# A change to a kernel

A Trainium2 kernel in raw Bass. Each change is traced through the code before it is run; then its result is given, and at the end why.

## The inputs

From the reference program:

~~~python
D_MODEL = 1024
BATCH = 1
SEQ = 256
DEPTH = 2
HEAD_DIM = 64
FOX_HEADS = 4
NSA_HEADS = 6
NSA_KV_HEADS = 2
DSA_HEADS = 6
MIX_WIDTH = (FOX_HEADS + NSA_HEADS + DSA_HEADS) * HEAD_DIM
ROPE_THETA = 10000.0
Q_BLOCK = 128
NSA_Q_BLOCK = 64
CMP_LEN = 32
CMP_STRIDE = 16
CMP_HIDDEN = 2 * HEAD_DIM
SEL_BLOCK = 64
SEL_TOPN = 16
WINDOW = 512
IDX_HEADS = 4
IDX_DIM = 64
DSA_TOPK = 256
N_EXPERTS = 64
N_GROUPS = 8
TOPK_GROUPS = 4
MOE_TOPK = 8
EXPERT_DIM = 256
SHARED_DIM = 256
ROUTED_SCALE = 2.5
MOE_BLOCK = 256
ALPHA = (2 * DEPTH) ** 0.25
BETA = (8 * DEPTH) ** -0.25
LN_EPS = 1e-5
NEG = -1e30
FORCE = 1e6
N_IN = sum(width for _, width in SEGMENTS)
kernel_name = 'hybrid_fox_nsa_dsa_moe_deepnorm'
_drawn_inputs = setup_inputs
def setup_inputs(seed: int = 0) -> dict:
    key = jax.random.key(seed)
    ks = jax.random.split(key, 24)
    def nrm(k, shape, scale):
        return jax.random.normal(k, shape, jnp.float32) * scale
    L = DEPTH
    return {
        'x': nrm(ks[0], (BATCH, SEQ, D_MODEL), 1.0),
        'w_in': nrm(ks[1], (L, D_MODEL, N_IN), D_MODEL ** -0.5),
        'fox_forget_bias': 3.0 + nrm(ks[2], (L, FOX_HEADS), 0.5),
        'cmp_pos_k': nrm(ks[3], (L, CMP_LEN, HEAD_DIM), 0.1),
        'cmp_w1_k': nrm(ks[4], (L, CMP_LEN * HEAD_DIM, CMP_HIDDEN), (CMP_LEN * HEAD_DIM) ** -0.5),
        'cmp_w2_k': nrm(ks[5], (L, CMP_HIDDEN, HEAD_DIM), CMP_HIDDEN ** -0.5),
        'cmp_pos_v': nrm(ks[6], (L, CMP_LEN, HEAD_DIM), 0.1),
        'cmp_w1_v': nrm(ks[7], (L, CMP_LEN * HEAD_DIM, CMP_HIDDEN), (CMP_LEN * HEAD_DIM) ** -0.5),
        'cmp_w2_v': nrm(ks[8], (L, CMP_HIDDEN, HEAD_DIM), CMP_HIDDEN ** -0.5),
        'w_out': nrm(ks[9], (L, MIX_WIDTH, D_MODEL), MIX_WIDTH ** -0.5 * BETA),
        'ln1_g': 1.0 + nrm(ks[10], (L, D_MODEL), 0.01),
        'ln1_b': nrm(ks[11], (L, D_MODEL), 0.01),
        'w_router': nrm(ks[12], (L, D_MODEL, N_EXPERTS), D_MODEL ** -0.5),
        'b_router': nrm(ks[13], (L, N_EXPERTS), 0.01),
        'w_gate': nrm(ks[14], (L, N_EXPERTS, D_MODEL, EXPERT_DIM), D_MODEL ** -0.5),
        'w_up': nrm(ks[15], (L, N_EXPERTS, D_MODEL, EXPERT_DIM), D_MODEL ** -0.5),
        'w_down': nrm(ks[16], (L, N_EXPERTS, EXPERT_DIM, D_MODEL), EXPERT_DIM ** -0.5 * BETA),
        'ws_gate': nrm(ks[17], (L, D_MODEL, SHARED_DIM), D_MODEL ** -0.5),
        'ws_up': nrm(ks[18], (L, D_MODEL, SHARED_DIM), D_MODEL ** -0.5),
        'ws_down': nrm(ks[19], (L, SHARED_DIM, D_MODEL), SHARED_DIM ** -0.5 * BETA),
        'ln2_g': 1.0 + nrm(ks[20], (L, D_MODEL), 0.01),
        'ln2_b': nrm(ks[21], (L, D_MODEL), 0.01),
    }
def setup_inputs(seed=0):
    import zlib
    import numpy as np
    out = dict(_drawn_inputs(seed))
    spreads = {}
    factors = {'cmp_pos_k': 4.265}
    for name, (base, spread) in spreads.items():
        noise = np.random.default_rng([zlib.crc32(name.encode()), seed]).standard_normal(out[name].shape)
        drawn = base * np.exp(spread * noise) if base else spread * noise
        out[name] = jnp.asarray(drawn.astype(out[name].dtype))
    for name, factor in factors.items():
        out[name] = (out[name] * factor).astype(out[name].dtype)
    return out
~~~

## The kernel

This version passes the check below. Parts that the changes do not touch are left out, as marked.

~~~python
import numpy as np
import concourse.bass as bass
from concourse import mybir
from contextlib import ExitStack
F32 = mybir.dt.float32
F32R = mybir.dt.float32r
BF16 = mybir.dt.bfloat16
I32 = mybir.dt.int32
ALU = mybir.AluOpType
ACT = mybir.ActivationFunctionType
AX = mybir.AxisListType.X
P = 128
DEPTH, D, T = 2, 1024, 256
TT = T // P
KD = D // P
HD = 64
FOX, NSA, GRP, DSA, IDX = 4, 6, 2, 6, 4
REP = NSA // GRP
SCALE = HD ** -0.5
PIECE = 256
N_IN_PIECES, N_OUT_PIECES = 11, 4
CROWS = 32
FROWS = 32
RING = 5
STREAM = [("in", c) for c in range(7)] + [("cmp", 0), ("cmp", 1)] + [("in", c) for c in range(7, 11)] + [("out", n) for n in range(4)]
SPLIT_IN = [n for n, (what, c) in enumerate(STREAM) if what == "in" and c >= 2]
SPLIT_OUT = [n for n, (what, c) in enumerate(STREAM) if what == "out"]
SPLIT = SPLIT_IN + SPLIT_OUT
HI_RING = 4
# ... lines 30 to 33 left out
CMP_LEN, CMP_STRIDE = 32, 16
NC = (T - CMP_LEN) // CMP_STRIDE + 1
# ... lines 36 to 54 left out
ALPHA = (2 * DEPTH) ** 0.25
LN_EPS = 1e-5
NEG = -1e30
TAKEN = -3.0e38
# ... lines 59 to 65 stand in the diff
M_F, M_G, M_W = V_MISC, V_MISC + 4, V_MISC + 22
UNITS = ([("fox", 0, 0), ("fox", 1, 1)]
         + [(k, 2 + r, r) for r in range(REP) for k in ("slc", "win")]
         + [("dsa", 5 + i, i) for i in range(3)])
NU = len(UNITS)
TURNS = []
for _u, (_k, _o, _r) in enumerate(UNITS):
# ... lines 73 to 78 stand in the diff
        self.eng, self.sem, self.n = eng, sem, 0
    def mark(self, ins):
        self.n += 1
        ins.then_inc(self.sem, 1)
    def link(self, ins):
        self.mark(ins)
        self.eng.wait_ge(self.sem, self.n)
# ... lines 86 to 92 left out
def build(nc, x, x_t, first, pieces, rows, small, moe_w, ws, router, lnw, consts, out):
    ctx = ExitStack()
    with ctx:
        at = [(nc.sbuf_base + 63) // 64 * 64]
# ... lines 97 to 113 left out
        piece = [place(f"piece{s}", [P, KD, PIECE]) for s in range(RING)]
# ... lines 115 to 118 left out
        xT = place("xT", [P, KD, T])
# ... lines 120 to 144 left out
        hgelu = place("hgelu", [2 * CROWS, 3, P])
        hgT = place("hgT", [P, 2 * CROWS])
        kcT = place("kcT", [P, 16])
        vc_sb = place("vc_sb", [16, GRP, HD])
        pc = place("pc", [P, TT, REP * GRP, 16])
# ... lines 150 to 153 left out
        ident = place("ident", [P, P])
# ... lines 155 to 204 left out
        bank = [ctx.enter_context(nc.psum_tensor(f"bank{b}", [P, 512], F32))[:, :] for b in range(8)]
# ... lines 206 to 210 left out
        def at(s, n, layers_back=0):
            return s, n + (here[0] - layers_back) * per_layer[s]
# ... lines 213 to 216 left out
        piece_ld = [sem(f"piece_loaded{s}", 16 * len(range(s or RING, len(STREAM), RING))) for s in range(RING)]
# ... lines 218 to 222 left out
        proj = sem("projected", 2 * N_IN_PIECES)
        out_dve, out_act = sem("projection_rotated", 12), sem("projection_copied", 6)
        hq_dve, hq_act = sem("rotated_heads", 12), sem("plain_heads", 6)
        turned, turned_out = sem("heads_transposed", 2 * len(TURNED)), sem("heads_in_sbuf", 2 * len(TURNED))
# ... lines 227 to 230 left out
        fabs, fln, lf_ready, cum, c_ready = sem("fox_abs", 1), sem("fox_ln", 1), sem("fox_log_forget", 1), sem("fox_cumsum", 1), sem("fox_rows_ready", 2)
        blk_ready, hid, gelu_u, gelu_e, gelu_ready = sem("cmp_blocks", 2), sem("cmp_hidden", 1), sem("gelu_arg", 1), sem("gelu_exp", 1), sem("gelu_ready", 1)
        kv_ps, kv_sb = sem("cmp_kv", 1), sem("cmp_kv_sb", 2)
        sc_ps, sc_sub, sc_exp, pc_ready = sem("cmp_scores", 1), sem("cmp_shifted", 1), sem("cmp_exp", 1), sem("cmp_probs", 1)
        s_ready, m_ready, e_ready, p_ready = sem("scores", NU), sem("row_max", NU), sem("exps", NU), sem("probs", NU)
        pt_ps, pt_sb, pv, o_sb = sem("probs_turned", len(TURNS)), sem("probsT_ready", len(TURNS)), sem("values_added", len(TURNS)), sem("heads_out", KD)
# ... lines 237 to 239 left out
        pad_ready, hg_ps, hg_sb = sem("block_padding_zero", 1), sem("gelu_turned", 1), sem("geluT_ready", 1)
# ... lines 241 to 258 left out
        xhi_ready, xlo_ready = sem("x_hi_ready", 2), sem("x_lo_ready", 2)
        hi_ready, lo_dve, lo_pool = sem("piece_hi_ready", len(SPLIT)), sem("piece_lo_by_vector", len(LO_VECTOR)), sem("piece_lo_by_gpsimd", len(LO_POOL))
        heads_split = sem("heads_split", KD)
        def piece_count(n):
            return 16 * (n // RING + (n % RING > 0))
        def parts_ready(eng, n):
            if n in LO_VECTOR:
                eng.wait_ge(*at(lo_dve, LO_VECTOR.index(n) + 1))
            else:
                eng.wait_ge(*at(lo_pool, LO_POOL.index(n) + 1))
        def hi_free(eng, n):
            q = SPLIT.index(n)
            if q >= HI_RING:
                what, c = STREAM[SPLIT[q - HI_RING]]
                assert what == "in"
                eng.wait_ge(*at(proj, 2 * c + 2))
        def flat_piece(t):
            return t[:, :, :].rearrange("p k c -> p (k c)")
        def hi_slot(n):
            return (SPLIT.index(n) - SPLIT.index(SPLIT_OUT[0])) % HI_RING
# ... lines 279 to 287 stand in the diff
            if c in (4, 5):
                return hq_ready(c)
            return out_act, 2 * [2, 3, 6].index(c) + 1
# ... lines 291 to 301 left out
        def copy_xT(act, first, t, banks, layers_back=0):
            for g in range(2):
                act.wait_ge(*at(xt_ps, first + 2 * t + g + 1, layers_back))
                act.copy(xT[:, 4 * g:4 * g + 4, t * P:(t + 1) * P], banks[g].rearrange("p (k c) -> p k c", k=4)).then_inc(xt_sb, 1)
        def first_half(eng, layer, half):
            ks = slice(half * KD // 2, (half + 1) * KD // 2)
            return eng.dma_start(piece[0][:, ks, :], first[layer, half].rearrange("p (k c) -> p k c", k=KD // 2)).then_inc(first_piece[half], 16)
        with nc.Block() as block:
            @block.sync
            def _(sp):
                for layer in range(DEPTH):
# ... lines 313 to 320 left out
                    def load_piece(n):
                        if n >= RING:
                            what, m = STREAM[n - RING]
                            if what == "in":
                                sp.wait_ge(*at(proj, 2 * m + 2))
# ... lines 326 to 384 left out
                    with sp.If(more > 0):
# ... lines 386 to 391 left out
                        if layer + 1 < DEPTH:
                            for g in range(2):
                                load_first(layer + 1, 0, g)
                            for n in range(1, RING):
                                load_first(layer + 1, n).then_inc(piece_ld[n], 16)
                    with sp.Else():
                        if layer + 1 < DEPTH:
                            sp.wait_ge(*at(main.gat, 2 * PAIRS))
                            for n in (2, 3):
                                load_first(layer + 1, n).then_inc(piece_ld[n], 16)
# ... lines 402 to 404 left out
                            for n in (1, 4):
                                load_first(layer + 1, n).then_inc(piece_ld[n], 16)
# ... lines 407 to 415 left out
            def _(pe):
                for layer in range(DEPTH):
                    here[0] = layer
                    over, over_ld = overs[layer], over_lds[layer]
                    def three_products(out_, n, t, ks, opens=True):
                        cols = slice(t * P, (t + 1) * P)
                        hi, lo = hi_of(n), piece_lo[n % RING]
                        for k in ks:
                            pe.matmul(out_, x_hi[:, k, cols], hi[:, k, :], start=(k == 0 and opens), stop=False, skip_group_check=True)
# ... lines 425 to 451 stand in the diff
                            j = turns.index((c, t))
                            writer, count = hq_ready(c)
                            pe.wait_ge(*at(writer, count + t))
                            if j >= 2:
                                pe.wait_ge(*at(turned_out, j - 1))
                            b, src = bank[4 + j % 2], hq[:, (2 * c + t) % 4, :]
                            for q in range(1 if c == 3 else 2):
                                mm = pe.transpose(b[:, q * P:(q + 1) * P], src[:, q * P:(q + 1) * P], ident[:, :])
                            mm.then_inc(turned, 1)
# ... lines 461 to 467 left out
                    def index_dots(i):
                        if i == 0:
                            pe.wait_ge(*at(turned_out, 4))
# ... lines 471 to 481 left out
                    def cmp_hidden():
                        pe.wait_ge(*at(c_ready, 2))
                        for kv in range(2):
                            n = STREAM.index(("cmp", kv))
                            pe.wait_ge(*at(piece_ld[n % RING], piece_count(n)))
                        pe.wait_ge(*at(pad_ready, 1))
                        pe.wait_ge(*at(blk_ready, 2))
                        for i in range(CPAIRS):
                            for kv in range(2):
                                n = STREAM.index(("cmp", kv))
                                w1 = piece[n % RING][:, :, :].rearrange("p k c -> p (k c)")
                                mm = pe.matmul(bank[7][kv * CROWS:(kv + 1) * CROWS, 0:P], blkT[:, kv, i, :], w1[:, i * P:(i + 1) * P],
                                               start=(i == 0), stop=(i == CPAIRS - 1))
# ... lines 495 to 504 stand in the diff
                            mm = pe.matmul(bank[6][0:NC, 64 + g * HD:64 + (g + 1) * HD], hgT[:, CROWS + g * NC:CROWS + (g + 1) * NC], smalls[:, HD:2 * HD], start=True, stop=True)
                        mm.then_inc(kv_ps, 1)
# ... lines 507 to 512 stand in the diff
                                t, rows_ = j // REP, slice(g * HD, (g + 1) * HD)
                                mm = pe.matmul(bank[6 + g][:, j * 16:j * 16 + NC], qkT[rows_, T_NQ + j % REP, t * P:(t + 1) * P], kcT[rows_, 0:NC], start=True, stop=True)
                            if j == TT * REP - 1:
                                mm.then_inc(sc_ps, 1)
# ... lines 517 to 531 stand in the diff
                        pair_dots(b0, b1, tq, tk)
                        if kind == "fox":
# ... lines 534 to 544 left out
                    def values(kind, h, i):
                        c = {"fox": V_F + (2 * i + h) * HD, "slc": V_S + h * HD, "win": V_W + h * HD, "dsa": V_D}[kind]
                        return slice(c, c + HD)
                    def turn_probs(v):
# ... lines 549 to 556 stand in the diff
                                for j in range(3):
                                    mm = pe.transpose(bank[4 + h][:, j * P:(j + 1) * P], prob[:, u % 2, h, j * P:(j + 1) * P], ident[:, :])
                        else:
                            pe.wait_ge(*at(pc_ready, 1))
                            for g in range(GRP):
                                for t in range(TT):
                                    mm = pe.transpose(bank[4][0:NC, (g * TT + t) * P:(g * TT + t + 1) * P], pc[:, t, u * GRP + g, 0:NC], ident[:, :])
                        mm.then_inc(pt_ps, 1)
                    def add_values(v):
                        what, u = TURNS[v]
                        pe.wait_ge(*at(pt_sb, v + 1))
                        if what == "unit":
                            kind, o, i = UNITS[u]
# ... lines 570 to 578 stand in the diff
                                mm = pe.matmul(ob[h * HD:(h + 1) * HD, P:T], vbuf[:, 1, values(kind, h, i)], probT[v % 2][:, h, T:T + P], start=False, stop=last, skip_group_check=True)
# ... lines 580 to 586 stand in the diff
                        for k in range(4 * g, 4 * g + 4):
                            mm = pe.matmul(ps_proj(0, t), xT[:, k, t * P:(t + 1) * P], piece[0][:, k, :], start=(k == 0), stop=(k == KD - 1))
                        if g == 1:
                            mm.then_inc(proj, 1)
# ... lines 591 to 630 left out
                    project(5)
                    fox_rows()
# ... lines 633 to 660 stand in the diff
                            mm = pe.matmul(out_, x_lo[:, k, cols], hi[:, :, k, :], start=False, stop=(k == KD - 1), skip_group_check=True)
                        return mm
                    early_k = 4
                    early_parts = [(c, k) for c in range(2) for k in range(early_k)]
                    def out_early(count):
                        for _ in range(count):
                            c, k = early_parts.pop(0)
                            if k == 0:
# ... lines 669 to 675 stand in the diff
                            pe.wait_ge(*at(e_ready, NU - 1))
                            pe.wait_ge(*at(heads_split, early_k))
                            out_early(3)
# ... lines 679 to 685 stand in the diff
                    out_early(len(early_parts))
                    pe.wait_ge(*at(e_ready, NU))
# ... lines 688 to 732 left out
                    def shared_part(part):
                        what, f, t = part
# ... lines 735 to 861 left out
            def _(act):
                own = Order(act, act_own)
                for layer in range(DEPTH):
# ... lines 865 to 886 left out
                    def read_turned(c):
# ... lines 888 to 931 left out
                    def split_hi(n):
                        act.wait_ge(*at(piece_ld[n % RING], piece_count(n)))
                        hi_free(act, n)
                        act.copy(flat_piece(hi_of(n)), flat_piece(piece[n % RING])).then_inc(hi_ready, 1)
# ... lines 936 to 945 left out
                    for g in range(2):
# ... lines 947 to 950 left out
                        act.copy(x_hi[:, 4 * g:4 * g + 4, :], xT[:, 4 * g:4 * g + 4, :]).then_inc(xhi_ready, 1)
# ... lines 952 to 970 left out
                    split_hi(10)
# ... lines 972 to 990 stand in the diff
                            act.wait_ge(*at(pt_ps, TURN_OF_UNIT[u - 2] + 1))
                        for h in range(2):
                            for q, (a, w) in enumerate(((0, P), (P, 2 * P))):
                                c = 2 * h + q
                                own.mark(act.activation(prob[:, u % 2, h, a:a + w], bank[score_bank(u) + h][:, a:a + w], ACT.Exp,
                                                        bias=sm_neg[:, u % 2, c:c + 1], scale=SCALE, accum_out=sm_sum[:, u % 2, c:c + 1]))
                        own.settle()
                        act.nop().then_inc(e_ready, 1)
                    def heads_out(v):
                        what, u = TURNS[v]
# ... lines 1001 to 1016 stand in the diff
                        if what == "unit":
                            for h in range(2):
                                own.mark(act.copy(probT[v % 2][:, h, :], bank[4 + h][:, 0:3 * P]))
                        else:
# ... lines 1021 to 1028 stand in the diff
                        act.copy(xs[0][t][:, :], x_sb[:, t, :]).then_inc(split_a, 1)
                    def router_out(t):
                        act.wait_ge(*at(logits, t + 1))
                        act.activation(rt[:, 0, t, :], bank[5][:, t * NE:(t + 1) * NE], ACT.Sigmoid).then_inc(lg_exp, 1)
                    def split_again(t):
                        act.wait_ge(*at(split_rest, t + 1))
                        act.copy(xs[1][t][:, :], rest[t][:, :]).then_inc(split_b, 1)
# ... lines 1036 to 1052 left out
                    def read_gathered(sw, par, k):
                        act.wait_ge(*at(sw.gat, 2 * k - 1))
                        act.copy(xgT[:, 0:4, :], A[:, :].rearrange("p (k c) -> p k c", k=4)).then_inc(sw.xg, 1)
                    def y_high(sw, par, k):
                        act.wait_ge(*at(sw.hotT, k))
                        for c in range(2):
                            act.wait_ge(*at(sw.dn, 2 * k + (c - 1)))
                            act.activation(y_hi[:, c * 512:(c + 1) * 512], (A, B)[c][:, :], ACT.Copy, scale=gslot[:, par:par + 1]).then_inc(sw.yh, 1)
                    def step(s, n, last=False, part=None):
# ... lines 1062 to 1064 left out
                        if part is not None and part[0] == "up":
                            _, f, t = part
                            act.wait_ge(*at(sh_ps, UPS_DONE[n] + 1))
                            act.copy(shT[:, f - 2, t * P:(t + 1) * P], C[:, 0:P]).then_inc(sh_up, 1)
# ... lines 1069 to 1134 left out
            def _(dve):
                own = Order(dve, dve_own)
                V = nc.vector
                for layer in range(DEPTH):
                    here[0] = layer
                    over = overs[layer]
                    def rotate(c, tiles=range(TT)):
                        for t in tiles:
# ... lines 1143 to 1157 left out
                            dve.nop().then_inc(out_dve, 1)
# ... lines 1159 to 1187 left out
                    def index_top():
                        for a in (0, 2 * P):
                            own.mark(V.tensor_tensor(score[:, a:a + P], score[:, a:a + P], cmask[:, 0, :], ALU.add))
                        own.settle()
                        for a, w in ((0, P), (P, 2 * P)):
                            s = score[:, a:a + w]
# ... lines 1194 to 1199 stand in the diff
                        own.settle()
                        V.tensor_copy(dmask[:, :], score[:, :]).then_inc(dmask_ready, 1)
                    def blocks(kv):
                        dve.wait_ge(*at(turned_out, 4 if kv == 0 else 6))
# ... lines 1204 to 1214 left out
                    def split_lo(n):
                        dve.wait_ge(*at(hi_ready, SPLIT.index(n) + 1))
                        V.tensor_tensor(flat_piece(piece_lo[n % RING]), flat_piece(piece[n % RING]),
                                        flat_piece(hi_of(n)).bitcast(F32), ALU.subtract).then_inc(lo_dve, 1)
                    for g in range(2):
                        dve.wait_ge(*at(xhi_ready, g + 1))
                        V.tensor_tensor(x_lo[:, 4 * g:4 * g + 4, :], xT[:, 4 * g:4 * g + 4, :], x_hi[:, 4 * g:4 * g + 4, :].bitcast(F32), ALU.subtract).then_inc(xlo_ready, 1)
# ... lines 1222 to 1236 left out
                    index_sum(0)
# ... lines 1238 to 1244 stand in the diff
                        for h in range(2):
                            for q, (a, w) in enumerate(((0, P), (P, 2 * P))):
                                own.mark(V.tensor_reduce(m[:, q, h:h + 1], bank[score_bank(u) + h][:, a:a + w], AX, ALU.max))
                        own.settle()
                        V.tensor_scalar(sm_neg[:, u % 2, :], sm_max[:, u % 2, :], -SCALE, None, ALU.mult).then_inc(m_ready, 1)
                    gv = gates[:, :, :].rearrange("p t (b g r) -> p b r g t", b=3, g=GRP)
                    def normalise(u):
                        kind, o, i = UNITS[u]
                        dve.wait_ge(*at(e_ready, u + 1))
                        r = sm_r[:, u % 2, :]
                        own.link(V.reciprocal(r, sm_sum[:, u % 2, :]))
                        if kind in ("slc", "win"):
                            rv = r.rearrange("p (h q) -> p h q", h=2)
                            own.link(V.tensor_tensor(rv, rv, gv[:, 1 if kind == "slc" else 2, i], ALU.mult))
                        for h in range(2):
                            for q, (a, w) in enumerate(((0, P), (P, 2 * P))):
                                pr = prob[:, u % 2, h, a:a + w]
# ... lines 1262 to 1267 stand in the diff
                    own.link(V.tensor_tensor(hu, hx, hx, ALU.mult))
                    c1 = float(np.sqrt(2 / np.pi))
# ... lines 1270 to 1281 stand in the diff
                    dve.wait_ge(*at(sc_ps, 1))
                    heads = REP * GRP
# ... lines 1284 to 1289 left out
                    for t in range(TT):
                        mx = pcs[:, 0, t * heads:(t + 1) * heads].unsqueeze(2).broadcast_to([P, heads, NC])
# ... lines 1292 to 1299 stand in the diff
                        own.link(V.reciprocal(pcs[:, 2, :], pcs[:, 1, :]))
                        for t in range(TT):
                            w = pcs[:, 2, t * heads:(t + 1) * heads]
                            wv = w.rearrange("p (r g) -> p r g", r=REP)
                            own.link(V.scalar_tensor_tensor(wv, wv, anyvis[:, t:t + 1], gv[:, 0, :, :, t], ALU.mult, ALU.mult))
                            own.mark(V.tensor_tensor(pc[:, t, :, 0:NC], pc[:, t, :, 0:NC], w.unsqueeze(2).broadcast_to([P, heads, NC]), ALU.mult))
                        own.settle()
                        dve.nop().then_inc(pc_ready, 1)
                    def split_last_out(half):
                        n, cols = SPLIT_OUT[3], slice(half * SLOT // 8, (half + 1) * SLOT // 8)
# ... lines 1310 to 1323 stand in the diff
                            maxima(u + 2)
                    o = KD - 1
                    dve.wait_ge(*at(o_sb, KD))
# ... lines 1327 to 1335 stand in the diff
                        xx = x_sb[:, t, cols]
                        own.mark(V.scalar_tensor_tensor(xx, xx, ln_s[:, t, 12:13], lnp[:, 0, cols], ALU.subtract, ALU.mult))
                    def stretch(t, cols):
                        own.settle()
                        xx = x_sb[:, t, cols]
                        V.scalar_tensor_tensor(xx, xx, ln_s[:, t, 18:19], lnp[:, 1, cols], ALU.mult, ALU.add).then_inc(ln_done, 1)
                    whole, halves = slice(0, D), (slice(0, 512), slice(512, D))
                    def deviations(second, tiles):
# ... lines 1344 to 1348 left out
                        V.tensor_scalar(v, ln_s[:, tiles[0]:tiles[-1] + 1, 13], LN_EPS, None, ALU.add).then_inc(ln_var, 1)
# ... lines 1350 to 1360 left out
                        dve.wait_ge(rows_ld, 16)
# ... lines 1362 to 1368 stand in the diff
                    sg, sb, best, gw, rk = (rt[:, j, :, :] for j in range(5))
# ... lines 1370 to 1445 left out
                    V.tensor_tensor(s_all, s_all, bank[6], ALU.mult).then_inc(sh_gate, 1)
# ... lines 1447 to 1483 left out
                        dve.nop()
# ... lines 1485 to 1491 stand in the diff
                        centre(1, 1, cols)
                        stretch(1, cols)
def shape_constants():
# ... lines 1495 to 1506 left out
    misc = np.concatenate([cvis.reshape(TT, P, 16).transpose(1, 0, 2).reshape(P, TT * 16),
                           vis.any(1).astype(np.float32).reshape(TT, P).T,
                           np.broadcast_to(np.arange(1, SLOTS + 1, dtype=np.float32), (P, SLOTS)),
                           np.tile(np.concatenate([np.array([[1 / SCALE, 0, 0, 1], [0, 1, -1 / SCALE, 0]], np.float32), np.zeros((FROWS - 2, 4), np.float32)]), (P // FROWS, 1))], 1)
# ... lines 1511 to 1516 left out
def column_order():
    at, off = {}, 0
# ... lines 1519 to 1521 left out
        at[name] = np.arange(off, off + width)
# ... lines 1523 to 1526 left out
    return [
        at["idx_q"],
        np.concatenate([at["idx_k"], at["dsa_k"], at["nsa_kc"]]),
        np.concatenate([at["nsa_vw"], at["dsa_v"], at["fox_f"], at["nsa_g"], at["idx_w"]]),
        np.concatenate([at["nsa_vc"], at["nsa_vs"]]),
# ... lines 1532 to 1539 stand in the diff
    L = DEPTH
# ... lines 1541 to 1550 left out
    heads = ([0, 1, 2, 3] + [FOX + gg * REP + r for r in range(REP) for gg in range(GRP)] + [FOX + NSA + h for h in range(DSA)])
# ... lines 1552 to 1590 left out
~~~

## The check

Each version is built for the chip and then run in the instruction-level simulator with its race detector on. The run must end, and the outputs must be finite and agree with the reference within bounds. A version can fail by a data race, a semaphore race, a deadlock, NaN or inf, wrong values, a read of memory that it has not written, or a refusal by the build. The simulator fills memory that was never written with NaN and refuses most reads of bytes that still belong to an earlier tile.

## Change 1, to the kernel above

~~~diff
--- before.py
+++ after.py
@@ -59,7 +59,7 @@
 BIG = 3.0e38
 ROPE_PIECES = (0, 1, 7, 8, 9, 10)
 TURNED = (0, 1, 3, 4, 5, 7, 8, 9, 10)
-TILE_OF = {0: 0, 4: 4, 5: 6, 7: 8, 8: 10, 9: 12, 10: 14}
+TILE_OF = {0: 0, 4: 4, 5: 6, 7: 8, 8: 10, 9: 14, 10: 12}
 T_IQ, T_IK, T_DK, T_FQ, T_FK, T_NQ, T_KS, T_DQ, T_KW = 0, 2, 3, 4, 6, 8, 11, 12, 15
 V_W, V_D, V_MISC, V_S, V_F = 0, 128, 192, 218, 346
 VCOLS = 602
@@ -73,6 +73,9 @@
     TURNS.append(("unit", _u))
     if _k == "win":
         TURNS.append(("cmp", _r))
+LATE = 7
+SINGLE = 4
+HEADS_BEFORE = {0: 5, 1: 7, 2: 9, 3: 10}
 TURN_OF_UNIT = {u: v for v, (k, u) in enumerate(TURNS) if k == "unit"}
 class Order:
     def __init__(self, eng, sem):
@@ -279,9 +282,13 @@
         def hi_of(n):
             return hi_ring[:, hi_slot(n)]
         def score_bank(u):
-            return 2 * ((u + 1) % 2)
+            return 2 if u < SINGLE else 2 * (u % 2)
         def ps_proj(c, t):
-            return bank[(2 * c + t) % 4][:, 0:PIECE]
+            return bank[(2 * c + t) % 4 if c < LATE else t][:, 0:PIECE]
+        def mixed_out(t, c):
+            return bank[2 * (1 - t) + c]
+        def head_out(o):
+            return bank[6 + o % 2][:, T:2 * T] if o < 2 else bank[6 + o % 2][:, 0:T]
         def proj_out(c):
             if c in ROPE_PIECES:
                 return out_dve, 2 * ROPE_PIECES.index(c) + 1
@@ -425,27 +432,27 @@
                             pe.matmul(out_, x_hi[:, k, cols], lo[:, k, :], start=False, stop=False, skip_group_check=True)
                             mm = pe.matmul(out_, x_lo[:, k, cols], hi[:, k, :], start=False, stop=(k == KD - 1), skip_group_check=True)
                         return mm
-                    def project(c, between=None):
+                    def project_tile(c, t):
                         n = STREAM.index(("in", c))
+                        if t == 0:
+                            if n in SPLIT:
+                                parts_ready(pe, n)
+                                pe.wait_ge(*at(xlo_ready, 2))
+                            else:
+                                pe.wait_ge(*at(piece_ld[n % RING], piece_count(n)))
+                        if c >= 2:
+                            reader, count = proj_out(c - 2 if c < LATE else c - 1)
+                            pe.wait_ge(*at(reader, count + t))
                         if n in SPLIT:
-                            parts_ready(pe, n)
-                            pe.wait_ge(*at(xlo_ready, 2))
+                            mm = three_products(ps_proj(c, t), n, t, range(KD))
                         else:
-                            pe.wait_ge(*at(piece_ld[n % RING], piece_count(n)))
+                            for k in range(KD):
+                                mm = pe.matmul(ps_proj(c, t), xT[:, k, t * P:(t + 1) * P], piece[n % RING][:, k, :],
+                                               start=(k == 0), stop=(k == KD - 1))
+                        mm.then_inc(proj, 1)
+                    def project(c):
                         for t in range(TT):
-                            if c >= 2:
-                                reader, count = proj_out(c - 2)
-                                pe.wait_ge(*at(reader, count + t))
-                            if n in SPLIT:
-                                for k in range(KD):
-                                    if between is not None:
-                                        between(t, k)
-                                    mm = three_products(ps_proj(c, t), n, t, (k,))
-                            else:
-                                for k in range(KD):
-                                    mm = pe.matmul(ps_proj(c, t), xT[:, k, t * P:(t + 1) * P], piece[n % RING][:, k, :],
-                                                   start=(k == 0), stop=(k == KD - 1))
-                            mm.then_inc(proj, 1)
+                            project_tile(c, t)
                     turns = [(c, t) for c in TURNED for t in range(TT)]
                     def turn_heads(c):
                         for t in range(TT):
@@ -495,10 +502,11 @@
                         mm.then_inc(hid, 1)
                     def cmp_turn():
                         pe.wait_ge(*at(gelu_ready, 1))
-                        pe.transpose(bank[6][:, 256:256 + 2 * CROWS], hgelu[:, 2, :], ident[0:2 * CROWS, 0:2 * CROWS]).then_inc(hg_ps, 1)
+                        pe.transpose(bank[7][:, P:P + 2 * CROWS], hgelu[:, 2, :], ident[0:2 * CROWS, 0:2 * CROWS]).then_inc(hg_ps, 1)
                     def cmp_kv():
                         pe.wait_ge(*at(hg_sb, 1))
                         pe.wait_ge(*at(small_ld, 32))
+                        pe.wait_ge(*at(o_sb, 1))
                         for g in range(GRP):
                             pe.matmul(bank[6][g * HD:(g + 1) * HD, 0:NC], smalls[:, 0:HD], hgT[:, g * NC:(g + 1) * NC], start=True, stop=True)
                         for g in range(GRP):
@@ -507,6 +515,7 @@
                     def cmp_scores(j):
                         if j == 0:
                             pe.wait_ge(*at(kv_sb, 2))
+                            pe.wait_ge(*at(o_sb, 2))
                             pe.wait_ge(*at(turned_out, 2 * TURNED.index(8) + 2))
                         if j < TT * REP:
                             for g in range(GRP):
@@ -517,15 +526,19 @@
                     def scores(u):
                         kind, o, i = UNITS[u]
                         b0, b1 = bank[score_bank(u)], bank[score_bank(u) + 1]
-                        if u >= 2:
+                        if 1 <= u < SINGLE:
+                            pe.wait_ge(*at(e_ready, u))
+                        elif u > SINGLE:
                             pe.wait_ge(*at(e_ready, u - 1))
                         if u == 0 and layer == 0:
                             pe.wait_ge(masks_ready, 1)
-                        if u < 2:
-                            pe.wait_ge(*at(out_dve, 2 * ROPE_PIECES.index(9 + u) + 2))
-                            pe.wait_ge(*at(turned_out, 2 * TURNED.index(5) + 2))
-                        if u == 2:
-                            pe.wait_ge(*at(turned_out, 2 * len(TURNED)))
+                        if u == 0:
+                            pe.wait_ge(*at(c_ready, 2))
+                        if u == SINGLE:
+                            pe.wait_ge(*at(out_dve, 2 * ROPE_PIECES.index(10) + 2))
+                        heads = {0: 5, 2: 8, 3: 9, NU - 3: 10}.get(u)
+                        if heads is not None:
+                            pe.wait_ge(*at(turned_out, 2 * TURNED.index(heads) + 2))
                         if kind == "dsa":
                             pe.wait_ge(*at(dmask_ready, 1))
                         tq, tk = {"fox": (T_FQ + i, T_FK + i), "slc": (T_NQ + i, T_KS), "win": (T_NQ + i, T_KW), "dsa": (T_DQ + i, T_DK)}[kind]
@@ -549,8 +562,8 @@
                         what, u = TURNS[v]
                         if v >= 1:
                             pe.wait_ge(*at(pt_sb, v))
-                        else:
-                            pe.wait_ge(*at(turned_out, 2 * len(TURNED)))
+                        if v in HEADS_BEFORE:
+                            pe.wait_ge(*at(turned_out, 2 * TURNED.index(HEADS_BEFORE[v]) + 2))
                         if what == "unit":
                             pe.wait_ge(*at(p_ready, u + 1))
                             for h in range(2):
@@ -570,9 +583,9 @@
                             first, last = kind != "win", kind not in ("slc", "win")
                             if first and o >= 2:
                                 pe.wait_ge(*at(o_sb, o - 1))
-                            if o == 0:
+                            if o == 2:
                                 pe.wait_ge(*at(sc_sub, 1))
-                            ob = bank[6 + o % 2]
+                            ob = head_out(o)
                             for h in range(2):
                                 pe.matmul(ob[h * HD:(h + 1) * HD, 0:T], vbuf[:, 0, values(kind, h, i)], probT[v % 2][:, h, 0:T], start=first, stop=False, skip_group_check=True)
                             for h in range(2):
@@ -580,7 +593,7 @@
                         else:
                             o = 2 + u
                             for g in range(GRP):
-                                mm = pe.matmul(bank[6 + o % 2][g * HD:(g + 1) * HD, 0:T], vc_sb[0:NC, g, :],
+                                mm = pe.matmul(head_out(o)[g * HD:(g + 1) * HD, :], vc_sb[0:NC, g, :],
                                                probT[v % 2][0:NC, :, :].rearrange("p h c -> p (h c)")[:, g * T:(g + 1) * T], start=False, stop=True, skip_group_check=True)
                         mm.then_inc(pv, 1)
                     def project_first(t, g):
@@ -633,28 +646,39 @@
                     turn_heads(4)
                     project(6)
                     turn_heads(5)
-                    project(7)
+                    project_tile(7, 0)
+                    scores(0)
+                    project_tile(7, 1)
                     cmp_hidden()
-                    project(8)
+                    turn_probs(0)
+                    scores(1)
+                    project_tile(8, 0)
+                    add_values(0)
+                    turn_heads(7)
+                    project_tile(8, 1)
                     cmp_turn()
-                    turn_heads(7)
+                    turn_probs(1)
                     cmp_kv()
-                    project(9)
+                    project_tile(9, 0)
+                    add_values(1)
                     turn_heads(8)
-                    def between(t, k):
-                        if t == 0:
-                            cmp_scores(k)
-                        elif k == 0:
-                            scores(0)
-                    project(10, between=between)
+                    project_tile(9, 1)
+                    for j in range(TT * REP):
+                        cmp_scores(j)
+                    scores(2)
+                    project_tile(10, 0)
                     turn_heads(9)
-                    scores(1)
+                    project_tile(10, 1)
+                    scores(3)
+                    turn_probs(2)
+                    scores(4)
+                    add_values(2)
                     turn_heads(10)
                     def out_product(t, c, ks):
                         cols = slice(t * P, (t + 1) * P)
                         first = SPLIT_OUT[2 * c]
                         hi, lo = hi_ring[:, hi_slot(first):hi_slot(first) + 2], lo_ring[:, first % RING:first % RING + 2]
-                        out_ = bank[2 * t + c].rearrange("p (n c) -> p n c", n=2)
+                        out_ = mixed_out(t, c).rearrange("p (n c) -> p n c", n=2)
                         for k in ks:
                             pe.matmul(out_, x_hi[:, k, cols], hi[:, :, k, :], start=(k == 0), stop=False, skip_group_check=True)
                             pe.matmul(out_, x_hi[:, k, cols], lo[:, :, k, :], start=False, stop=False, skip_group_check=True)
@@ -669,7 +693,7 @@
                                 for n in (2 * c, 2 * c + 1):
                                     parts_ready(pe, SPLIT_OUT[n])
                             out_product(0, c, (k,))
-                    for v, (what, u) in enumerate(TURNS):
+                    for v, (what, u) in list(enumerate(TURNS))[3:]:
                         if what == "unit" and u + 2 < NU:
                             scores(u + 2)
                         if v == len(TURNS) - 2:
@@ -679,7 +703,7 @@
                         if v == len(TURNS) - 1:
                             out_early(1)
                         turn_probs(v)
-                        if v >= 1:
+                        if v > 3:
                             add_values(v - 1)
                     out_early(1)
                     add_values(len(TURNS) - 1)
@@ -972,19 +996,6 @@
                     read_plain(6)
                     read_turned(5)
                     split_hi(11)
-                    act.wait_ge(*at(gelu_u, 1))
-                    act.activation(hgelu[:, 1, :], hgelu[:, 1, :], ACT.Exp, scale=1.0).then_inc(gelu_e, 1)
-                    split_hi(12)
-                    act.wait_ge(*at(hg_ps, 1))
-                    act.copy(hgT[:, :], bank[6][:, 256:256 + 2 * CROWS]).then_inc(hg_sb, 1)
-                    read_turned(7)
-                    act.wait_ge(*at(kv_ps, 1))
-                    act.copy(kcT[:, 0:NC], bank[6][:, 0:NC]).then_inc(kv_sb, 1)
-                    act.copy(vc_sb[0:NC, :, :], bank[6][0:NC, 64:64 + P].rearrange("p (g c) -> p g c", g=GRP)).then_inc(kv_sb, 1)
-                    split_hi(SPLIT_OUT[0])
-                    read_turned(8)
-                    split_hi(SPLIT_OUT[1])
-                    split_hi(SPLIT_OUT[2])
                     def exps(u):
                         act.wait_ge(*at(m_ready, u + 1))
                         if u >= 2:
@@ -1001,16 +1012,9 @@
                         kind, o, _ = UNITS[u] if what == "unit" else ("cmp", 2 + u, 0)
                         if kind in ("fox", "dsa", "cmp"):
                             act.wait_ge(*at(pv, v + 1))
-                            act.copy(xT[:, o, :], bank[6 + o % 2][:, 0:T]).then_inc(o_sb, 1)
-                    act.wait_ge(*at(sc_sub, 1))
-                    act.activation(pc[:, :, :, 0:NC], pc[:, :, :, 0:NC], ACT.Exp, scale=SCALE).then_inc(sc_exp, 1)
-                    exps(0)
-                    split_hi(SPLIT_OUT[3])
-                    read_turned(9)
-                    read_turned(10)
-                    for v, (what, u) in enumerate(TURNS):
-                        if what == "unit" and u + 1 < NU:
-                            exps(u + 1)
+                            act.copy(xT[:, o, :], head_out(o)).then_inc(o_sb, 1)
+                    def probs_out(v):
+                        what, u = TURNS[v]
                         act.wait_ge(*at(pt_ps, v + 1))
                         if v >= 2:
                             act.wait_ge(*at(pv, v - 1))
@@ -1021,8 +1025,38 @@
                             own.mark(act.copy(probT[v % 2][0:NC, :, :].rearrange("p h c -> p (h c)")[:, 0:2 * T], bank[4][0:NC, :]))
                         own.settle()
                         act.nop().then_inc(pt_sb, 1)
-                        if v >= 1:
-                            heads_out(v - 1)
+                    exps(0)
+                    probs_out(0)
+                    act.wait_ge(*at(gelu_u, 1))
+                    act.activation(hgelu[:, 1, :], hgelu[:, 1, :], ACT.Exp, scale=1.0).then_inc(gelu_e, 1)
+                    exps(1)
+                    heads_out(0)
+                    read_turned(7)
+                    split_hi(12)
+                    act.wait_ge(*at(hg_ps, 1))
+                    act.copy(hgT[:, :], bank[7][:, P:P + 2 * CROWS]).then_inc(hg_sb, 1)
+                    probs_out(1)
+                    act.wait_ge(*at(kv_ps, 1))
+                    act.copy(kcT[:, 0:NC], bank[6][:, 0:NC]).then_inc(kv_sb, 1)
+                    act.copy(vc_sb[0:NC, :, :], bank[6][0:NC, 64:64 + P].rearrange("p (g c) -> p g c", g=GRP)).then_inc(kv_sb, 1)
+                    split_hi(SPLIT_OUT[0])
+                    heads_out(1)
+                    read_turned(8)
+                    split_hi(SPLIT_OUT[1])
+                    split_hi(SPLIT_OUT[2])
+                    act.wait_ge(*at(sc_sub, 1))
+                    act.activation(pc[:, :, :, 0:NC], pc[:, :, :, 0:NC], ACT.Exp, scale=SCALE).then_inc(sc_exp, 1)
+                    exps(2)
+                    read_turned(9)
+                    split_hi(SPLIT_OUT[3])
+                    probs_out(2)
+                    exps(3)
+                    read_turned(10)
+                    for v, (what, u) in list(enumerate(TURNS))[3:]:
+                        if what == "unit" and u + 1 < NU:
+                            exps(u + 1)
+                        probs_out(v)
+                        heads_out(v - 1)
                     heads_out(len(TURNS) - 1)
                     def split_x(t):
                         normalised(act, 0, t)
@@ -1194,6 +1228,7 @@
                             for _ in range(TOPK // 8):
                                 own.link(V.max(top8[:, :], s))
                                 own.link(V.match_replace(s, top8[:, :], s, TAKEN))
+                        maxima(0)
                         own.link(V.tensor_scalar(score[:, :], score[:, :], -2.0e38, NEG, ALU.is_gt, ALU.mult))
                         for a in (0, 2 * P):
                             own.mark(V.tensor_tensor(score[:, a:a + P], score[:, a:a + P], cmask[:, 0, :], ALU.add))
@@ -1238,7 +1273,6 @@
                     index_sum(1)
                     blocks(0)
                     blocks(1)
-                    index_top()
                     def maxima(u):
                         dve.wait_ge(*at(s_ready, u + 1))
                         m = sm_max[:, u % 2, :].rearrange("p (h q) -> p q h", h=2)
@@ -1262,6 +1296,9 @@
                                 own.mark(V.tensor_scalar(pr, pr, r[:, 2 * h + q:2 * h + q + 1], None, ALU.mult))
                         own.settle()
                         dve.nop().then_inc(p_ready, 1)
+                    index_top()
+                    normalise(0)
+                    rotate(7, (0,))
                     dve.wait_ge(*at(hid, 1))
                     hx, hu, ho = (hgelu[:, j, :] for j in range(3))
                     own.link(V.tensor_copy(hx, bank[7][0:2 * CROWS, 0:P]))
@@ -1270,12 +1307,13 @@
                     own.link(V.tensor_scalar(hu, hu, -2 * c1 * 0.044715, -2 * c1, ALU.mult, ALU.add))
                     own.link(V.tensor_tensor(hu, hu, hx, ALU.mult))
                     V.tensor_scalar(hu, hu, 80.0, None, ALU.min).then_inc(gelu_u, 1)
-                    rotate(7, (0,))
+                    maxima(1)
+                    rotate(7, (1,))
                     dve.wait_ge(*at(gelu_e, 1))
                     own.link(V.tensor_scalar(hu, hu, 1.0, None, ALU.add))
                     own.link(V.reciprocal(hu, hu))
                     V.tensor_tensor(ho, hx, hu, ALU.mult).then_inc(gelu_ready, 1)
-                    rotate(7, (1,))
+                    normalise(1)
                     rotate(8)
                     split_lo(12)
                     rotate(9)
@@ -1292,8 +1330,7 @@
                         own.mark(V.tensor_tensor(pc[:, t, :, 0:NC], pc[:, t, :, 0:NC], mx, ALU.subtract))
                     own.settle()
                     dve.nop().then_inc(sc_sub, 1)
-                    maxima(0)
-                    rotate(10)
+                    maxima(2)
                     def cmp_norm():
                         dve.wait_ge(*at(sc_exp, 1))
                         own.link(V.tensor_reduce(pcs[:, 1, :].rearrange("p (t h) -> p t h", t=TT), pc[:, :, :, 0:NC], AX, ALU.add))
@@ -1310,14 +1347,16 @@
                         dve.wait_ge(*at(hi_ready, len(SPLIT)))
                         own.mark(V.tensor_tensor(flat_piece(piece_lo[n % RING])[:, cols], flat_piece(piece[n % RING])[:, cols],
                                                  flat_piece(hi_of(n)).bitcast(F32)[:, cols], ALU.subtract))
-                    maxima(1)
-                    for u in range(NU):
+                    cmp_norm()
+                    normalise(2)
+                    rotate(10)
+                    maxima(3)
+                    maxima(4)
+                    for u in range(3, NU):
                         normalise(u)
-                        if u == 3:
-                            cmp_norm()
-                        if u in (4, 6):
-                            split_last_out(u // 6)
-                        if u == 6:
+                        if u in (5, 7):
+                            split_last_out(u // 7)
+                        if u == 7:
                             own.settle()
                             dve.nop().then_inc(lo_dve, 1)
                         if u + 2 < NU:
@@ -1327,9 +1366,9 @@
                     dve.wait_ge(*at(heads_split, KD - 1))
                     own.link(V.tensor_copy(x_hi[:, o, :], xT[:, o, :]))
                     V.tensor_tensor(x_lo[:, o, :], xT[:, o, :], x_hi[:, o, :].bitcast(F32), ALU.subtract).then_inc(heads_split, 1)
-                    def add_sublayer(t, c):
+                    def add_sublayer(t, c, sublayer):
                         xx = x_sb[:, t, c * 512:(c + 1) * 512]
-                        own.link(V.scalar_tensor_tensor(xx, xx, ALPHA, bank[2 * t + c], ALU.mult, ALU.add))
+                        own.link(V.scalar_tensor_tensor(xx, xx, ALPHA, sublayer, ALU.mult, ALU.add))
                         own.mark(V.bn_stats(ln_s[:, t, c * 6:c * 6 + 6], xx))
                     def centre(second, t, cols):
                         dve.wait_ge(*at(ln_ld, 16 * (second + 1)))
@@ -1362,7 +1401,7 @@
                     for t in range(TT):
                         for c in range(2):
                             dve.wait_ge(*at(mix, 2 * t + c + 1))
-                            add_sublayer(t, c)
+                            add_sublayer(t, c, mixed_out(t, c))
                         deviations(0, (t,))
                         stretch(t, whole)
                     V.tensor_copy(upperb[:, :], upper[:, 0, 0:P])
@@ -1485,7 +1524,7 @@
                     for c in range(2):
                         for t in range(TT):
                             dve.wait_ge(*at(combined, c * TT + t + 1))
-                            add_sublayer(t, c)
+                            add_sublayer(t, c, bank[2 * t + c])
                     deviations(1, (0, 1))
                     stretch(0, whole)
                     for cols in halves if layer == DEPTH - 1 else (whole,):
@@ -1532,8 +1571,8 @@
         at["fox_q"], at["fox_k"], at["fox_v"],
         np.concatenate(nq[0:4]),
         np.concatenate(nq[4:6] + [at["nsa_ks"]]),
+        np.concatenate([at["dsa_q"][PIECE:], at["nsa_kw"]]),
         at["dsa_q"][0:PIECE],
-        np.concatenate([at["dsa_q"][PIECE:], at["nsa_kw"]]),
     ]
 def lay_out(inputs):
     g = {k: np.asarray(v) for k, v in inputs.items()}
~~~

### Trace

1. Hunks in diff order.
 - `TILE_OF` swaps 9→14 and 10→12. `LATE`, `SINGLE` and `HEADS_BEFORE` are new.
 - `score_bank`, `ps_proj`, `mixed_out` and `head_out` set banks 0-3, 6 and 7.
 - `project` splits into `project_tile`. `cmp_turn` moves to `bank[7][:, 128:192]`. `o_sb` waits enter `cmp_kv` and `cmp_scores`.
 - `scores`, `turn_probs` and `add_values` get new waits.
 - The PE, ACT and DVE orders are interleaved. `maxima(0)` sits inside `index_top`, and `cmp_norm` comes earlier.
 - `add_sublayer` takes its bank as an argument. The last two input pieces trade columns.

2. Columns. Piece 9 is now `dsa_q[256:384]` plus `nsa_kw`, one 128-column tile each, going to tiles 14 and 15. Piece 10 is `dsa_q[0:256]`, going to 12 and 13. `T_DQ`=12 and `T_KW`=15 still hold. Window unit u=3 waits for heads 9, and dsa unit u=8 (`NU - 3`) waits for heads 10. Unit u=2 needs tiles 8 and 11 and waits for heads 8. The swap is consistent.

3. Projection banks. c=5 used banks 2,3 and c=6 used banks 0,1. c=7 uses banks 0,1 and waits `proj_out(6)`: `out_act` 5, then 6. c=8 waits `out_dve` 5, 6; c=9 waits 7, 8; c=10 waits 9, 10. Each names the previous reader of that bank. `proj` still rises in the order 2c+1, 2c+2.

4. Score banks. u=0..3 use banks 2,3; u=4 uses 0,1; u=5 uses 2,3; u=6 uses 0,1.
 - u=0: `turned_out` 10 implies that piece 5 left banks 2,3.
 - u=1,2,3: `e_ready` u means the preceding exps, and the maxima they waited on, are finished.
 - u=4: `out_dve` 12 frees banks 0,1 from piece 10.
 - u=5: `e_ready` 4 covers u=3. u=6: `e_ready` 5 covers u=4. u=10 follows u=8 under `e_ready` 9.

5. Banks 4,5, shared by head and probability transposes.
 - `turn_probs(0)` waits `turned_out` 10. `add_values(0)` waits `pt_sb` 1 before `turn_heads(7)`.
 - `turn_probs(1)` waits 12, and `add_values(1)` waits `pt_sb` 2 before `turn_heads(8)`.
 - `turn_probs(2)` waits 16, and `add_values(2)` waits `pt_sb` 3 before `turn_heads(10)`. `turn_probs(3)` waits 18.
 No transpose lands on unread data.

6. Bank 6. Head 0 occupies columns 256:512. Would `cmp_kv` meet ACT's read of it in this bank? `pe.wait_ge(*at(o_sb, 1))` puts it after the ACT copy. `cmp_scores` follows `kv_sb` 2. Head 2 waits `sc_sub` 1, so DVE has finished with the scores. Its three contributions (v=2,3,4) meet no other start in bank 6; v=5 goes to bank 7.

7. Bank 7. `cmp_hidden` writes columns 0:128 and DVE copies them to `hx`. `cmp_turn` waits `gelu_ready`, later in that chain. ACT copies 128:192, and `cmp_kv` waits `hg_sb`, before `add_values(1)` opens head 1. `cmp_scores` waits `o_sb` 2. No same-bank access by two engines is open here. The 256-wide slices fit both head placements.

8. Deadlock run, first stretch. PE: tile (7,0), scores 0, tile (7,1), hidden. `blk_ready` 2 comes before `index_top`. DVE takes `s_ready` 1 and gives `m_ready` 1; ACT gives `e_ready` 1; `normalise(0)` gives `p_ready` 1; `turn_probs(0)` proceeds. `rotate(7,(0,))` gives `out_dve` 5 for tile (8,0). `scores(1)` precedes that tile, so `maxima(1)` is fed before `rotate(7,(1,))`. ACT then reaches `heads_out(0)` with pv=1.

9. Middle stretch. `cmp_turn` needs `gelu_ready`, whose exp ACT issued earlier. `normalise(1)` needs `e_ready` 2, issued before `heads_out(0)`. `turn_probs(1)` needs `turned_out` 12 from `read_turned(7)`. `cmp_kv` follows `hg_sb`. `split_hi(13)` needs proj 16, `split_hi(14)` 18, `split_hi(15)` 20, all reached by tile (9,1). `cmp_scores` needs `turned_out` 14, then gives `sc_ps`.

10. Later stretch. `split_lo(12)` needs `hi_ready` 9, present. ACT's `split_hi(16)` waits proj 22; tile (10,1) needs `out_dve` 10 only, so there is no cycle. `normalise(2)` and `rotate(10)` precede `maxima(3)`. `scores(3)` needs `turned_out` 16 and `scores(4)` `out_dve` 12. `maxima(4)` waits `s_ready` 5, after `turn_probs(2)` took `p_ready` 3, already given. `read_turned(10)` follows `add_values(2)`, fed by `probs_out(2)`. The loop from v=3 issues scores 5 to 10 once each. PE adds values 3 to 12 inside it and 13 after. ACT sends heads from v=2.

11. Softmax slots. `exps(4)` rewrites prob slot 0 after `pt_ps` 3. `maxima(4)` follows `normalise(2)` on DVE, so `sm_sum` slot 0 was consumed before `m_ready` 5. `probT` slot v%2 waits pv v-1: for v=2 that is 1. `maxima(0)` inside `index_top` resolves its name at the call, after its definition.

12. Output projection. `mixed_out(0,c)` is banks 2,3. `e_ready` 10 means u=9, an odd unit, has left them. `e_ready` 11 releases banks 0,1 from u=10. DVE reads `mixed_out(t, c)`. The transposes of tile 0 that follow choose their banks in lines left out. If they used banks 0,1, they would meet the unread t=1 sum. The printed lines do not settle that.

13. `heads_out(0)` now writes `xT[:, 0, :]` before pieces 9 and 10 are projected. Do the projections read `xT`? Pieces c≥2 are in `SPLIT` and read `x_hi`/`x_lo`, so `xT` is safe. But head outputs are later split back into `x_hi` and `x_lo`. Only head 7 is printed, on DVE behind `o_sb` 8. The lines for heads 0 to 6 are left out. Formerly `o_sb` 1 implied every projection was done through PE order; now it does not. If those lines wait only for `o_sb`, rewriting `x_hi[:, 0, :]` could race `project_tile(10, 0)`. An explicit `proj` wait there would close it. `heads_split` itself gates only PE's reads.

14. Last-half split. `split_last_out` runs at u=5 and u=7 with halves 0 and 1 (5//7=0, 7//7=1). `lo_dve` is raised at u=7. `out_early` needs it only near v=12, and `normalise(7)` does not depend on that, so it terminates.

15. Weighing. The printed bank reuse, slots and wait cycles all close. The riskiest printed access is head 0 beside the compressed work in bank 6, closed by `pe.wait_ge(*at(o_sb, 1))`. The remaining exposure is the unseen re-split of heads 0 to 6 (a data race) and the unseen transpose banks of step 12. Neither is shown to fail, so the forecast is a pass with substantial doubt, a data race being the leading alternative.

Verdict before the run: it passes the check (chance of passing: 57 in 100).

### Result

The version passed the check. It also gave the right result on a Trainium2 chip.

## Why change 1 passed

A near version failed with a data race:

~~~text
PsumBankConflict: PSUM bank conflict (core 0): DVE READ(bank0) and the earlier PE WRITE(bank0) both use PSUM bank 0, partitions 0-31, and nothing orders them: the earlier instruction is PE instruction #38 and engine DVE is only synchronized with PE instructions through #28.
Prior Instruction I-730 :  PE Matmult out=[dt.float32@bank0_set+256:[[512, 128], [1, 256]]] in=[dt.float32@piece1_55_set+1280:[[2048, 128], [1, 256]], dt.float32@xT_61_set+1280:[[2048, 128], [1, 128]]] start_tensor_calc=False stop_tensor_calc=False tile_size=(128, 128) tile_position=(0, 0) 
[cut]
~~~

From that version to this one (the hunks that bear on the fault; 5 others are left out):

~~~diff
--- before.py
+++ after.py
@@ -74,4 +74,5 @@
     if _k == "win":
         TURNS.append(("cmp", _r))
+LATE = 7
 SINGLE = 4
 HEADS_BEFORE = {0: 5, 1: 7, 2: 9, 3: 10}
@@ -284,5 +285,7 @@
             return 2 if u < SINGLE else 2 * (u % 2)
         def ps_proj(c, t):
-            return bank[t][:, c % 2 * PIECE:(c % 2 + 1) * PIECE]
+            return bank[(2 * c + t) % 4 if c < LATE else t][:, 0:PIECE]
+        def mixed_out(t, c):
+            return bank[2 * (1 - t) + c]
         def head_out(o):
             return bank[6 + o % 2][:, T:2 * T] if o < 2 else bank[6 + o % 2][:, 0:T]
@@ -439,5 +442,5 @@
                                 pe.wait_ge(*at(piece_ld[n % RING], piece_count(n)))
                         if c >= 2:
-                            reader, count = proj_out(c - 2)
+                            reader, count = proj_out(c - 2 if c < LATE else c - 1)
                             pe.wait_ge(*at(reader, count + t))
                         if n in SPLIT:
@@ -504,4 +507,5 @@
                         pe.wait_ge(*at(hg_sb, 1))
                         pe.wait_ge(*at(small_ld, 32))
+                        pe.wait_ge(*at(o_sb, 1))
                         for g in range(GRP):
                             pe.matmul(bank[6][g * HD:(g + 1) * HD, 0:NC], smalls[:, 0:HD], hgT[:, g * NC:(g + 1) * NC], start=True, stop=True)
~~~

It could most easily break where the projections change banks. `bank[(2 * c + t) % 4 if c < LATE else t][:, 0:PIECE]` keeps pieces 0 to 6 alternating between banks 0,1 and banks 2,3, so piece 1 stays away from piece 0's output. For c from 2 to 6, the `proj_out(c - 2)` wait covers each bank's previous user. From piece 7 every piece uses banks 0,1, and `c - 2 if c < LATE else c - 1` waits for the immediately preceding piece.

The near version packed consecutive pieces into two halves of `bank[t]` and still waited for `proj_out(c - 2)`. Its message shows a PE write at `bank0_set+256` from `piece1_55` and `xT_61`. That offset and operand point to piece 1, tile 0. The DVE read of bank 0 is likely `rotate` on piece 0. At c=1 no reader wait exists at all, because it stands under `if c >= 2`.

Disjoint columns do not help. The message forbids the unordered pair by bank and partitions, and the Trainium skill's PSUM page says that the hazard is per bank and quadrant. The near version's chip behaviour was not run.

In bank 6, `pe.wait_ge(*at(o_sb, 1))` likewise keeps `cmp_kv` behind ACT's copy of head 0.

The trace in hindsight. The forecast was right. Step 3 decided most of it: piece 7 waits `out_act` 5 and 6, pieces 8 to 10 wait `out_dve` 5 to 10, and each names the bank's previous reader. It began at c=5 and did not test the early pair c=0, c=1, which the near version broke; the alternating formula there is unchanged. Steps 6 and 7 closed banks 6 and 7 correctly.

Step 14 is imprecise in "out_early needs it only near v=12". The calls of 3 at v=12 and 1 at v=13 use only c=0; the fifth part, the first with c=1, comes after the loop.

Steps 12 and 13 rested on left-out lines: the later transpose banks, and the splitting of heads 0 to 6. The passing run shows no race in either for this version. Step 13 is false in "heads_split itself gates only PE's reads": the printed `dve.wait_ge(*at(heads_split, KD - 1))` also gates DVE's split of head 7.

To carry over. When projection outputs are moved between PSUM banks, list each bank's previous reader from the first piece onward and find the wait that covers it, counting another half of the same bank as the same bank.
